# A change to a kernel

A Trainium2 kernel in raw Bass. Each change is traced through the code before it is run; then its result is given, and at the end why.

## The inputs

From the reference program:

~~~python
D_MODEL = 1024
BATCH = 1
SEQ = 512
DEPTH = 2
N_A_LAYERS = DEPTH // 2
N_B_LAYERS = DEPTH - N_A_LAYERS
MLSTM_HEADS = 8
MLSTM_QK_DIM = D_MODEL // 2 // MLSTM_HEADS
MLSTM_V_DIM = D_MODEL // MLSTM_HEADS
MLSTM_CHUNK = 64
MLSTM_SPLITS = [MLSTM_HEADS * MLSTM_QK_DIM, MLSTM_HEADS * MLSTM_QK_DIM, MLSTM_HEADS * MLSTM_V_DIM,
                MLSTM_HEADS * MLSTM_V_DIM, MLSTM_HEADS, MLSTM_HEADS]
MLSTM_IN = sum(MLSTM_SPLITS)
FOX_HEADS = 16
FOX_HEAD_DIM = D_MODEL // FOX_HEADS
FOX_BLOCK = 128
D_FF = 2816
CONV_WIDTH = 3
EPS = 1e-6
GRID_W = 64
CTX_LEN = 256
CHUNK = 128
A_GROUPS = 4
A_W = D_MODEL // 2
A_GROUP_DIM = A_W // A_GROUPS
B_HEAD_DIM = 64
B_W = D_MODEL // 2
B_HEADS = B_W // B_HEAD_DIM
WIN_H = 8
WIN_W = 16
MIX_IN = 2 * A_W + 3 * B_W
MIX_OUT = A_W + B_W
CONV_K = 31
CONV_W = D_MODEL
FFN = 4 * D_MODEL
N_EVEN = (DEPTH + 1) // 2
N_ODD = DEPTH // 2
NEG = -1e30
_drawn_inputs = setup_inputs
def setup_inputs(seed=0):
    out = dict(first_inputs(seed))
    for name, value in second_inputs(seed + 1).items():
        if name != "x":
            out[name + "_2"] = value
    return out
def setup_inputs(seed=0):
    import zlib
    import numpy as np
    out = dict(_drawn_inputs(seed))
    spreads = {}
    factors = {'ctx_2': 7.063,
     'c_ctx_2': 3.069,
     'norm_g_2': 3.366,
     'ln_v_g_2': 8.0,
     'b_sp_2': 7.914,
     'rpb_2': 64.0,
     'b_pw1_2': 35.934,
     'b_dw_2': 26.412,
     'ln_c_g_2': 41.724,
     'ln_c_b_2': 64.0,
     'b_pw2_2': 64.0}
    for name, (base, spread) in spreads.items():
        noise = np.random.default_rng([zlib.crc32(name.encode()), seed]).standard_normal(out[name].shape)
        drawn = base * np.exp(spread * noise) if base else spread * noise
        out[name] = __import__('jax').numpy.asarray(drawn.astype(out[name].dtype))
    for name, factor in factors.items():
        out[name] = (out[name] * factor).astype(out[name].dtype)
    return out
~~~

## The kernel

This version passes the check below. Parts that the changes do not touch are left out, as marked.

~~~python
from contextlib import ExitStack
import concourse.bass as bass
from concourse import mybir
ALU = mybir.AluOpType
ACT = mybir.ActivationFunctionType
AX = mybir.AxisListType
F32 = mybir.dt.float32
F32R = mybir.dt.float32r
P = 128
T = 512
TB = T // P
D = 1024
DT = D // P
CTX = 256
# ... lines 15 to 20 stand in the diff
FF2 = 4096
SLOTS = 4
KC = 4
GC = 256
CONV_K = 31
PAD = CONV_K // 2
# ... lines 27 to 45 left out
VBLOCKS = -(-VROWS // P)
# ... lines 47 to 61 left out
MIX_STAGES = ["m_q0", "m_k0", "m_v0", "m_o0", "m_v1", "m_o1", "m_q1", "m_k1", "m_v2", "m_o2", "m_v3", "m_o3"]
# ... lines 63 to 66 left out
MIX_PAIRS = 4
# ... lines 68 to 71 left out
def linear_plan():
# ... lines 73 to 90 left out
    for name, n, k in stages:
        plan[name] = dict(name=name, groups=n, ktiles=k, chunk=c, group=g)
# ... lines 93 to 95 left out
FILLS = ["pre0", "mlstm", "ffn0", "kv", "pre1", "fox", "ffn1", "ctx", "even", "mix", "mlp0", "odd", "conf", "mlp1"]
FILL = {name: 8 * i for i, name in enumerate(FILLS)}
# ... lines 98 to 108 left out
READY = {name: 8 * i for i, name in enumerate(f for f in FILLS if f not in ("mlstm", "fox", "mix", "conf", "ffn0", "ffn1", "kv", "pre0"))}
HIDDEN = {"f0": 0, "f1": 22, "s0": 44, "s1": 60}
def build(nc, a, out, consts):
    plan, chunks = linear_plan()
    with ExitStack() as ctx:
# ... lines 114 to 134 left out
        S = at("S", 188 * K, [P, 4, T])
# ... lines 136 to 147 left out
        ident = small("ident", [P, P])
# ... lines 149 to 184 left out
        o_tm = at("o_tm", 16 * K, [P, TB, D])
# ... lines 186 to 226 left out
        G = ctx.enter_context(nc.psum_tensor("G", [P, 4, 512], F32))
        M = ctx.enter_context(nc.psum_tensor("M", [P, 4, 512], F32))
# ... lines 229 to 235 left out
        h_lo = sem("h_lo")
# ... lines 237 to 290 left out
        ml = {k: sem(f"ml_{k}") for k in ("bc", "n1", "e", "s", "p", "num", "den", "ss", "z", "f", "y", "t")}
        fx = {k: sem(f"fx_{k}") for k in ("bc", "n0", "s", "m", "e", "p", "t", "pt", "o", "y")}
        na = {k: sem(f"na_{k}") for k in ("s", "m", "e", "p", "t", "pt", "o", "y")}
        (rp_dma, tb_t, tb_r, tb_b, sg_y, nv_t, nv_c, tb_e, ctx_dma, ct_t, ct_c, wsp_dma, sg_t, sg_w, sg_dg, sg_bc, sg_b, sg_v,
         sg_r, sg_n, sg_m, glu_a, cv_d, cv_s, cv_m, cv_t, cv_y, cv_w, cv_pe, cv_v, cv_a, cv_x, cv_h, fin_t, fin_m, fin_c) = [
            sem(k) for k in ("rp_dma tb_t tb_r tb_b sg_y nv_t nv_c tb_e ctx_dma ct_t ct_c wsp_dma sg_t sg_w sg_dg sg_bc sg_b "
                             "sg_v sg_r sg_n sg_m glu_a cv_d cv_s cv_m cv_t cv_y cv_w cv_pe cv_v cv_a cv_x cv_h fin_t fin_m "
                             "fin_c").split()]
# ... lines 299 to 306 left out
        def wait_read(eng, name, g):
            n = group_of(name, g)
            eng.wait_ge(pair_read[n % 2], n // 2 + 1)
        def wait_all_read(eng, name):
            last = plan[name]["groups"] - 1
            wait_read(eng, name, last - 1)
            wait_read(eng, name, last)
# ... lines 314 to 317 left out
        def keep_warm(pe, name):
            for _ in range(WARM.get(name, 0)):
                pe.matmul(M[:, 2, 0:GC], ident[:], VT[:, 0:GC], start=True, stop=True, skip_group_check=True)
        ident4 = ident[:].unsqueeze(1).to_broadcast([P, TB, P])
        def h_ready_wait(eng, name, t):
            eng.wait_ge(h_ready, READY[name] + t + 1)
        def fill_act(act, name, ready, shift, after, n=T, after_upper=None, tiles=range(DT)):
# ... lines 325 to 341 left out
        def fill_dve(dve, name, produce, shift, after, n=T, after_upper=None):
            def low(t):
                if t == KC and after_upper:
                    dve.wait_ge(chunk_used, after_upper)
                dve.wait_ge(h_hi, FILL[name] + t + 1)
# ... lines 347 to 351 left out
                ins.then_inc(h_lo, 1)
            if after:
                dve.wait_ge(chunk_used, after)
            for t in range(DT):
                if FILL[name] + t - 3 > 0:
                    dve.wait_ge(h_lo, FILL[name] + t - 3)
# ... lines 358 to 367 left out
        def squares_act(act, name, src, stage):
            st = plan[stage]
            first = 8 * NORM[name]
            def evacuate(i, p, g):
                if not in_last(stage, g):
                    wait_read(act, stage, g)
                for m in range(2):
# ... lines 375 to 377 left out
                    if in_last(stage, g):
                        if m == 0:
                            act.wait_ge(bank_sum, LAST_SUMS[stage])
                        elif name in PIPED:
# ... lines 382 to 384 left out
                    if name in PIPED and g == 3 and m:
                        act.activation(SQ[:, m, LEFT], src[:, g * 2 + m, LEFT], ACT.Square).then_inc(left_sq, 1)
                        wait_read(act, stage, g)
                        act.activation(SQ[:, m, RIGHT], src[:, g * 2 + m, RIGHT], ACT.Square).then_inc(n_sq, 1)
                        continue
                    act.activation((SQ if g else SA)[:, m:m + 1, :], src[:, ds(g * 2 + m, 1), :],
                                   ACT.Square).then_inc(n_sq, 1)
            return evacuate
        def squared_banks(act, stage, name, p, g):
            for m in range(2):
# ... lines 395 to 397 left out
                if m:
                    act.activation(SQ[:, m, LEFT], G[:, 2 * p + m, LEFT], ACT.Square).then_inc(left_sq, 1)
                    act.activation(SQ[:, m, RIGHT], G[:, 2 * p + m, RIGHT], ACT.Square).then_inc(n_sq, 1)
                else:
                    act.activation(SQ[:, m, :], G[:, 2 * p + m, :], ACT.Square).then_inc(n_sq, 1)
# ... lines 403 to 414 left out
        def norm_act(act, name, src, ready, blocks=TB, scale=1.0 / D):
            i, n = NORM[name], blocks * P
            for t in range(DT if src is not None else 0):
# ... lines 418 to 420 left out
                act.activation(SQ[:, t % 2, 0:n], src[:, t, 0:n], ACT.Square).then_inc(n_sq, 1)
# ... lines 422 to 435 left out
        def unscaled_act(act, name, source, weight, after):
            first = 8 * NORM[name]
            for t in range(DT):
                act.wait_ge(x_ready, RESIDS[source] + t + 1)
                act.wait_ge(n_ss, first + t - 1)
                act.activation(SQ[:, t % 2, :], X[:, t, :], ACT.Square).then_inc(n_sq, 1)
# ... lines 442 to 445 left out
        def stored_squares_act(act, name, source, weight, after, behind):
            for t in range(DT):
# ... lines 448 to 451 left out
                act.activation(squared[:, t, :], X[:, t, :], ACT.Square).then_inc(n_sq, 1)
# ... lines 453 to 458 left out
        def unscaled_dve(dve, name, weight, t):
            dve.wait_ge(h_hi, FILL[name] + t + 1)
            dve.scalar_tensor_tensor(H_lo[:, t, :], X[:, t, :], weight(t), H_hi[:, t, :], ALU.mult,
                                     ALU.subtract).then_inc(h_lo, 1)
# ... lines 463 to 469 left out
        def pre_dve(dve, name, src, gain, shift, after, blocks=TB):
# ... lines 471 to 499 left out
        def split_hi(act, chunk):
            j = chunk % SLOTS
            act.wait_ge(raw_landed[j], 32 * (chunk // SLOTS + 1))
            act.wait_ge(chunk_used, chunk + 1)
            act.activation(w_hi[:, j, :], raw[:, j, :], ACT.Copy).then_inc(hi_done, 1)
        def split_lo(dve, chunk):
# ... lines 506 to 517 stand in the diff
                    yield
                if evacuate:
                    if not last:
                        eng.wait_ge(chunk_used, 2 * n + 6 + (g == 0 and name in PAIRED_FIRST))
                    evacuate(g // 2, n % 2, g)
                    yield
        def in_last(name, g):
            return name in LAST_BANKS and g == plan[name]["groups"] - 1
        def last_bank_wait(eng, name, g, m):
            if m == 0:
                eng.wait_ge(bank_done, LAST_BANKS[name])
            else:
                eng.wait_ge(chunk_used, 2 * group_of(name, g) + 6)
        def held(eng, name, split):
            split(eng, 2 * group_of(name, plan[name]["groups"] - 1) + 5)
        def groups(eng, name, split, evacuate, spare=None):
            finish(group_steps(eng, name, split, evacuate, spare))
# ... lines 535 to 548 left out
        def ffn1_act(act, layer):
# ... lines 550 to 552 left out
            for part in range(3):
                def up(i, p, g):
# ... lines 555 to 568 left out
                    if layer == 1 and part == 2 and g < 4:
                        for t in (2 * g, 2 * g + 1):
                            act.wait_ge(ct_c, t + 1)
                            act.wait_ge(n_ss, 8 * NORM["ctx"] + t - 1)
                            act.activation(ct_sq[:, t % 2, :], ct[:, t, :], ACT.Square).then_inc(n_sq, 1)
                steps = group_steps(act, f"f{layer}_up{part}", split_hi, up)
# ... lines 575 to 579 left out
                if part == 2:
                    act.preload_act_table_set(LN_EXP)
# ... lines 582 to 587 left out
                groups(act, f"f{layer}_down{part}", split_hi,
                       (down, None, squares_act(act, f"fpost{layer}", Y, f"f{layer}_down2"))[part])
        def ffn1_dve(dve, link, layer, spare=None):
            base = HIDDEN[f"f{layer}"]
            cw = ROW["ffn_conv_w"] + 132 * layer
            for part in range(3):
# ... lines 594 to 620 left out
                groups(dve, f"f{layer}_up{part}", split_lo, up,
                       (lambda j: spare(j) if j == 0 else None) if spare and part else None)
# ... lines 623 to 647 left out
                groups(dve, f"f{layer}_down{part}", split_lo, down if part else None, spare)
# ... lines 649 to 687 left out
        def pool_mod(pool):
            pool.wait_ge(h_lo, FILL["pre0"] + 8)
# ... lines 690 to 702 left out
            pool.wait_ge(h_lo, FILL["even"] + 8)
# ... lines 704 to 724 left out
        def mod_columns(pe, layer):
            count = 3 if layer else 4
            pe.wait_ge(mod_e, 4 * layer + count)
            for r in range(count):
                for q in range(4):
                    first = 16 * r + q
                    mm = pe.matmul(M[:, 3, first:first + 13:4], mod_source(r)[:, q * P:q * P + P], ident[:, 0:P:32],
# ... lines 732 to 759 left out
        def mlstm_pe(pe, linear, linear_units, gate_rows, from_h, squares_behind):
            h0 = from_h("pre0")
            mode = {"q": "F", "k": "F", "v": "T", "o": "T"}
            def row_turns():
                pe.wait_ge(row_c, 2)
                for q, r in enumerate((4, 2)):
                    for b in range(TB):
                        mm = pe.transpose(M[:, 3, (q * TB + b) * 8:(q * TB + b) * 8 + 8],
                                          mrows[0:8, r, b * P:b * P + P], ident[0:8, 0:8])
                mm.then_inc(row_t, 1)
            def rows_of(q):
                if q:
                    pe.wait_ge(ml["p"], 8 * q)
                else:
                    pe.wait_ge(log_c, 1)
                for e in range(2):
                    h = 2 * q + e
                    pe.matmul(M[:, e, :], sel_x[0:40, h:h + 1].to_broadcast([40, P]), m_row[:], start=True,
                              stop=True).then_inc(ml["bc"], 1)
            def scores(q, piece):
                if piece == 0:
                    wait_read(pe, f"m_q{q // 2}", 0)
                    wait_read(pe, f"m_k{q // 2}", 0)
                    pe.wait_ge(ml["e"], 8 * q + 7)
                else:
                    pe.wait_ge(ml["p"], 8 * q + (2, 6)[piece - 1])
                for s, col in (((0, 0),), ((1, 0), (3, 3 * P)), ((2, 0),))[piece]:
                    for e in range(2):
                        hs = slice(HP * e, HP * e + HP)
                        mm = pe.matmul(M[:, e, col:col + T - s * P], mK[hs, q, s * P:s * P + P], mQ[hs, q, s * P:T],
                                       start=(col == 0), stop=True, skip_group_check=True)
# ... lines 791 to 819 stand in the diff
                    next(units)
                    pe.wait_ge(setup_c, 2)
                    pe.wait_ge(n_sd, NORM["pre0"] + 1)
                    for b in range(TB):
                        mm = pe.transpose(M[:, 1, b:b + 1], log_row[0:1, b * P:b * P + P], ident[0:1, 0:1])
                    mm.then_inc(log_t, 1)
# ... lines 826 to 833 left out
            work = woven()
            for q in range(MIX_PAIRS):
                for slot, count in enumerate(WOVEN_UNITS[q]):
                    for _ in range(count):
                        next(work)
                    if slot < 3:
                        scores(q, slot)
                    if slot == 3:
                        if q < MIX_PAIRS - 1:
                            rows_of(q + 1)
                        else:
# ... lines 845 to 859 stand in the diff
                g = int(name[3])
                if name[2] == "q":
                    def out(i, p, _):
                        act.activation(two(mQ, g), G[:, 2 * p:2 * p + 2, :], ACT.Copy,
                                       scale=0.125).then_inc(pair_read[p], 1)
                elif name[2] == "k":
                    def out(i, p, _):
                        act.activation(two(mK, g), G[:, 2 * p:2 * p + 2, :], ACT.Copy).then_inc(pair_read[p], 1)
                elif name[2] == "v":
# ... lines 869 to 876 left out
                        one.then_inc(pair_read[p], 1)
                else:
                    def out(i, p, _):
                        for b in range(TB):
                            one = act.activation(o_tm[:, b, g * GC:g * GC + GC], tokens_out(p)[:, b], ACT.Sigmoid,
                                                 scale=token_root[:, b:b + 1])
# ... lines 883 to 889 stand in the diff
            act.wait_ge(log_t, 1)
            act.activation(log_T[:], M[:, 1, 0:TB], ACT.Copy).then_inc(log_c, 1)
            act.wait_ge(log_c, 1)
            act.activation(token_root[:], log_T[:], ACT.Exp, scale=-0.5).then_inc(log_c, 1)
            act.wait_ge(row_d, 1)
            act.activation(mrows[0:8, 2, :], mrows[0:8, 2, :], ACT.Exp).then_inc(row_a, 1)
# ... lines 896 to 902 left out
            def decays(h):
                act.wait_ge(ml["bc"], h + 1)
                act.wait_ge(ml["n1"], h + 1)
                for s in range(TB):
# ... lines 907 to 909 left out
                        one = act.activation(part[:, P:T - s * P], M[:, h % 2, (s + 1) * P:T], ACT.Exp, bias=bias,
                                             scale=-1.0)
                    one.then_inc(ml["e"], 1)
            def squares(h):
                act.wait_ge(ml["num"], h + 1)
# ... lines 915 to 921 stand in the diff
                act.wait_ge(ml["z"], h + 1)
                act.activation(n3[:, h, :], n2[:, h, :], ACT.Ln, scale=1.0 / P).then_inc(ml["f"], 1)
                act.wait_ge(ml["f"], 2 * h + 1)
                act.activation(n3[:, h, :], n3[:, h, :], ACT.Exp, scale=-0.5).then_inc(ml["f"], 1)
            def woven():
                for name in MIX_WOVEN:
                    yield from evacuations(name)
            act.preload_act_table_set(LN_EXP)
# ... lines 930 to 932 left out
            work, taken = woven(), 0
            def follow(q, slot):
                nonlocal taken
                for _ in range(woven_steps(q, slot, 3) - taken):
                    next(work)
# ... lines 938 to 943 stand in the diff
                    factor(h)
# ... lines 945 to 956 stand in the diff
                act.wait_ge(ml["t"], t + 1)
                act.activation(H_hi[:, t, :], turned(t), ACT.Copy, scale=vt("mlstm_norm", t)).then_inc(h_hi, 1)
        def low_turned(dve, tiles):
            for t in tiles:
                dve.wait_ge(h_hi, FILL["mlstm"] + t + 1)
# ... lines 962 to 968 stand in the diff
            dve.wait_ge(n_row, NORM["pre0"] + 1)
            dve.tensor_tensor(mrows[0:8, 1, :], M[32:40, 2, :], root[32:40, :], ALU.mult)
            link(dve.tensor_tensor(mrows[0:8, 5, :], M[96:104, 2, :], root[96:104, :], ALU.mult))
            link(dve.scalar_tensor_tensor(mrows[0:8, 1, :], mrows[0:8, 1, :], b_m[:, 1:2], mrows[0:8, 5, :], ALU.add,
                                          ALU.add))
# ... lines 974 to 984 left out
            keys = lows("m_k0")
# ... lines 986 to 993 left out
            dve.tensor_copy(sel_x[0:32, :], ident[0:32, 0:16])
            dve.tensor_copy(sel_x[32:48, :], ident[32:48, 32:48])
# ... lines 996 to 1001 left out
            finish(lows("m_v0"))
# ... lines 1003 to 1008 left out
            finish(lows("m_o0"))
            finish(lows("m_v1"))
            def masked(h):
                dve.wait_ge(ml["bc"], h + 1)
                if h >= 2:
                    dve.wait_ge(ml["ss"], h - 1)
# ... lines 1015 to 1018 left out
                one.then_inc(ml["n1"], 1)
            masked(0)
            masked(1)
            finish(lows("m_o1"))
            def weighted(h, s, piece, col):
                q, e = h // 2, h % 2
                dve.wait_ge(ml["s"], 3 * q + piece)
                dve.wait_ge(ml["e"], 8 * q + 4 * e + s + 1)
                part = m_part(h, s)
# ... lines 1028 to 1038 stand in the diff
                dve.scalar_tensor_tensor(n2[:, h, :], n1[:, h, :], EPS * P, stat[:, h, 0:4], ALU.mult,
                                         ALU.add).then_inc(ml["z"], 1)
            def output(h):
                dve.wait_ge(ml["f"], 2 * h + 2)
# ... lines 1043 to 1049 stand in the diff
                for name in MIX_WOVEN:
                    yield from lows(name)
            work, taken = woven(), 0
            def follow(q, slot):
                nonlocal taken
                for _ in range(woven_steps(q, slot, 2) - taken):
                    next(work)
                    taken += 1
            for q in range(MIX_PAIRS):
                for piece, parts in ((1, ((0, 0),)), (2, ((1, 0), (3, 3 * P))), (3, ((2, 0),))):
                    for e in range(2):
# ... lines 1061 to 1078 stand in the diff
        WOVEN_STEPS = (8 * 7 - FOX_AHEAD) // 2
        xl_at = [0, P, 3 * P, 6 * P]
        def units_by(step):
            return min(FOX_AHEAD + 2 * (step + 1), 8 * 7)
        def evacuated_by(step, each):
            done = units_by(step) if step >= 0 else FOX_AHEAD
# ... lines 1085 to 1098 left out
        def fox_pe(pe, linear, linear_units, from_h, squares_behind):
            def scores(n):
# ... lines 1101 to 1105 left out
                elif n > FOX_TWICE:
                    pe.wait_ge(fx["m"], 2 * n - 2)
                elif n:
# ... lines 1109 to 1114 left out
            def turn(n, e):
                b = n % TB
                if 2 * n + e:
                    pe.wait_ge(fx["pt"], 2 * n + e)
                pe.wait_ge(fx["p"], 2 * n + e + 1)
                for s in range(b + 1):
                    place = s if e == 0 else b - s
                    mm = pe.transpose(M[:, 2, place * P:place * P + P], probs(e, b)[:, s * P:s * P + P], ident[:])
                mm.then_inc(fx["t"], 1)
# ... lines 1124 to 1134 left out
            def row(h):
                if h == 0:
                    pe.wait_ge(row_c, 5)
                elif h // 2 >= 3:
# ... lines 1139 to 1150 left out
            work = woven()
            next(work)
            next(work)
            wait_all_read(pe, "kv_k")
            scores(0)
            next(work)
            next(work)
            outs = linear_units("x_out", H_hi, H_lo, need=from_h("fox"), behind=squares_behind("post1"), every=1)
            def unit(n):
                if n < WOVEN_STEPS:
                    next(work)
            for n in range(FOX_STEPS):
                q, b = n // TB, n % TB
                if n == WOVEN_STEPS:
                    finish(work)
# ... lines 1166 to 1168 left out
                if n >= 2:
                    turn(n - 2, 0)
# ... lines 1171 to 1173 left out
                if n >= 2:
                    turn(n - 2, 1)
# ... lines 1176 to 1180 left out
            for n in (FOX_STEPS - 2, FOX_STEPS - 1):
                for e in range(2):
                    turn(n, e)
# ... lines 1184 to 1187 left out
        def fox_act(act):
# ... lines 1189 to 1191 left out
            def evacuations(name):
# ... lines 1193 to 1203 left out
                return group_steps(act, name, split_hi, out)
            act.wait_ge(mod_s, 1)
            keys = group_steps(act, "kv_k", split_hi, None)
# ... lines 1207 to 1231 left out
            def turned(n, e):
                q, b = n // TB, n % TB
                if b == 0 and q:
                    act.wait_ge(fx["o"], q)
                act.wait_ge(fx["t"], 2 * n + e + 1)
                act.activation(turned_probs(e, b), M[:, 2, 0:(b + 1) * P].rearrange("p (s n) -> p s n", n=P),
                               ACT.Copy).then_inc(fx["pt"], 1)
# ... lines 1239 to 1244 left out
            act.preload_act_table_set(EXP_TANH)
# ... lines 1246 to 1251 left out
            work, taken = woven(), 0
            for n in range(FOX_STEPS):
                q, b = n // TB, n % TB
                exps(n, 0)
                if n >= 2:
                    turned(n - 2, 0)
                exps(n, 1)
                if n >= 2:
                    turned(n - 2, 1)
                if b < 2 and q < FOX_PAIRS - 1:
                    row(2 * (q + 1) + b)
                for _ in range(evacuated_by(n - 1, 3) - taken):
                    next(work)
                    taken += 1
                if n == WOVEN_STEPS:
                    finish(work)
# ... lines 1268 to 1270 left out
            for e in range(2):
                turned(FOX_STEPS - 2, e)
            mixed(6)
            for e in range(2):
                turned(FOX_STEPS - 1, e)
            mixed(7)
            act.preload_act_table_set(LN_EXP)
        def fox_dve(dve, link):
            def produce(t):
                if t >= KC:
                    dve.wait_ge(h_lo, FILL["pre1"] + t - 3)
                dve.scalar_tensor_tensor(S[:, t % 4, :], X[:, t, :], vt("norm_mix_pre", 8 + t), root, ALU.mult,
                                         ALU.mult).then_inc(h_ready, 1)
            def low(t):
                dve.wait_ge(h_hi, FILL["pre1"] + t + 1)
                dve.tensor_tensor(H_lo[:, t, :], S[:, t % 4, :], H_hi[:, t, :], ALU.subtract).then_inc(h_lo, 1)
# ... lines 1287 to 1289 left out
            lows = group_steps(dve, "kv_k", split_lo, keys_out)
# ... lines 1291 to 1299 left out
            next(lows)
            next(lows)
            next(lows)
# ... lines 1303 to 1307 left out
            next(lows)
            next(lows)
            next(lows)
# ... lines 1311 to 1313 left out
            next(lows)
            next(lows)
            next(lows)
# ... lines 1317 to 1321 left out
            next(lows)
            for t in range(KC, DT):
                low(t)
            finish(lows)
# ... lines 1326 to 1356 left out
            def mixed(t):
                dve.wait_ge(h_hi, FILL["fox"] + t + 1)
                dve.tensor_tensor(H_lo[:, t, :], Y[:, t, :], H_hi[:, t, :], ALU.subtract).then_inc(h_lo, 1)
            masked(0)
            finish(group_steps(dve, "x_q0", split_lo, None))
            masked(1)
            def woven():
                for name in FOX_STAGES[1:]:
                    yield from group_steps(dve, name, split_lo, None)
            work, taken = woven(), 0
            for n in range(FOX_STEPS):
# ... lines 1368 to 1378 left out
                for _ in range(evacuated_by(n - 2, 2) - taken):
                    next(work)
                    taken += 1
                if n == WOVEN_STEPS + 1:
                    finish(work)
# ... lines 1384 to 1415 left out
        def bias_rows_pe(pe):
            pe.wait_ge(rp_dma, 64)
            pe.transpose(M[:, 2, 0:120], rp[:], ident[0:120, 0:120]).then_inc(tb_t, 1)
# ... lines 1419 to 1442 left out
        def gating_turns(pe):
            pe.wait_ge(wsp_dma, 16)
            for g in range(4):
                mm = pe.transpose(M[:, 2, g * P:g * P + P], S[:, 0, g * P:g * P + P], ident[:])
# ... lines 1447 to 1501 left out
        def near_pe(pe, linear, linear_units, from_h, squares_behind):
            even = from_h("even")
            def scores(n):
# ... lines 1505 to 1510 left out
                elif n > NEAR_TWICE:
                    pe.wait_ge(na["m"], 2 * n - 2)
                elif n:
# ... lines 1514 to 1524 left out
            def turn(n, e):
                b = n % TB
                if 2 * n + e:
                    pe.wait_ge(na["pt"], 2 * n + e)
                pe.wait_ge(na["p"], 2 * n + e + 1)
                for s in range(4):
                    col = (s + 2 * (b == 0)) % 4 * P
                    mm = pe.transpose(M[:, 2, s * P:s * P + P], nL[e][b][:, col:col + P], ident[:])
                mm.then_inc(na["t"], 1)
# ... lines 1534 to 1558 left out
            for g in range(2):
                wait_read(pe, "n_v", g)
                for b in range(TB):
                    for m in range(2):
                        col = GC * (b % 2) + P * m
                        mm = pe.transpose(M[:, 2 * g + b // 2, col:col + P], nVF[:, 2 * g + m, b * P:b * P + P], ident[:])
# ... lines 1565 to 1573 left out
            work = woven()
            next(work)
# ... lines 1576 to 1578 left out
            next(work)
            outs = linear_units("n_out", H_hi, H_lo, need=from_h("mix"), behind=squares_behind("mlp0"), every=1)
            for n in range(NEAR_STEPS):
                q, b = n // TB, n % TB
                if n == 6:
                    finish(work)
                if NEAR_UNITS[n]:
                    next(work)
                if b == 2 and q:
                    values(q - 1)
                if n >= 2:
                    turn(n - 2, 0)
                for _ in range(NEAR_UNITS[n] - 1):
                    next(work)
                if n in (10, 11, 13, 15):
                    next(outs)
                if n >= 2:
                    turn(n - 2, 1)
# ... lines 1597 to 1599 left out
            for n in (NEAR_STEPS - 2, NEAR_STEPS - 1):
                for e in range(2):
                    turn(n, e)
# ... lines 1603 to 1606 left out
        def near_act(act):
            def evacuations(name):
# ... lines 1609 to 1620 left out
                return group_steps(act, name, split_hi, out)
# ... lines 1622 to 1634 left out
            def turned(n, e):
                q, b = n // TB, n % TB
                if b == 0 and q:
                    act.wait_ge(na["o"], q)
                act.wait_ge(na["t"], 2 * n + e + 1)
                act.activation(nPT[e][:, :, b * P:b * P + P], M[:, 2, :].rearrange("p (s n) -> p s n", n=P),
                               ACT.Copy).then_inc(na["pt"], 1)
# ... lines 1642 to 1649 left out
            act.preload_act_table_set(LN_EXP)
# ... lines 1651 to 1654 left out
            groups(act, "n_v", split_hi, values_out)
# ... lines 1656 to 1669 left out
            work, taken = woven(), 0
            for n in range(NEAR_STEPS):
                exps(n, 0)
                if n >= 2:
                    turned(n - 2, 0)
                exps(n, 1)
                if n >= 2:
                    turned(n - 2, 1)
                for _ in range(near_by(n - 1, 3) - taken):
                    next(work)
                    taken += 1
                if n == 8:
                    finish(work)
# ... lines 1683 to 1685 left out
            for e in range(2):
                turned(NEAR_STEPS - 2, e)
            mixed(6)
            for e in range(2):
                turned(NEAR_STEPS - 1, e)
            mixed(7)
        def near_dve(dve, link):
            gating_stats(dve, link)
            groups(dve, "n_v", split_lo, None)
            gating_centred(dve, link)
            finish(group_steps(dve, "n_q0", split_lo, None))
# ... lines 1697 to 1701 left out
            finish(group_steps(dve, "n_k0", split_lo, None))
# ... lines 1703 to 1725 left out
            def mixed(t):
                dve.wait_ge(h_hi, FILL["mix"] + t + 1)
                dve.tensor_tensor(H_lo[:, t, :], Y[:, t, :], H_hi[:, t, :], ALU.subtract).then_inc(h_lo, 1)
            def woven():
                for name in ("n_q1", "n_k1"):
                    yield from group_steps(dve, name, split_lo, None)
            work, taken = woven(), 0
            for n in range(NEAR_STEPS):
# ... lines 1734 to 1741 left out
                for _ in range(near_by(n - 2, 2) - taken):
                    next(work)
                    taken += 1
                if n == 8:
                    finish(work)
# ... lines 1747 to 1753 left out
        def add_to_x(dve, link, name, mod, first, behind=None, spare=None, norm=None):
            def evacuate(i, p, g):
# ... lines 1756 to 1777 left out
            groups(dve, name, split_lo, evacuate, spare)
        def ffn2_act(act, layer, then):
            for part in range(4):
# ... lines 1781 to 1786 left out
                groups(act, f"s{layer}_up{part}", split_hi, up)
                if part == 3:
                    act.preload_act_table_set(LN_EXP)
                    if layer == 0:
                        mod_rows(act, 1, range(3))
                groups(act, f"s{layer}_down{part}", split_hi,
                       squares_act(act, then, X, f"s{layer}_down3") if part == 3 else None)
        def ffn2_dve(dve, link, layer):
            modulation = modulation_steps(dve, link, 1) if layer == 0 else iter(())
            def spare(j):
                next(modulation, None)
            for part in range(4):
# ... lines 1799 to 1804 left out
                groups(dve, f"s{layer}_up{part}", split_lo, up, spare)
# ... lines 1806 to 1808 left out
                add_to_x(dve, link, f"s{layer}_down{part}", mods[layer], 40,
                         f"s{layer}_down{part - 1}" if part else ("n_out", "p_2")[layer], spare,
# ... lines 1811 to 1893 left out
        def second_act(act):
# ... lines 1895 to 1900 left out
            def squared(t):
# ... lines 1902 to 1904 left out
                act.activation(even_sq[:, t % 2, :] if t else even_sum[:], X[:, t, :], ACT.Square).then_inc(n_sq, 1)
# ... lines 1906 to 1933 left out
            for r in range(COPIES):
                act.activation(quarter_ident[quarter(r), :], ident[quarter(r), quarter(r)], ACT.Copy).then_inc(cv_h, 1)
# ... lines 1936 to 1974 left out
            last = group_of("p_1", DT - 1)
            act.wait_ge(chunk_used, 2 * last + 6)
# ... lines 1977 to 1980 left out
            for t in range(DT):
                act.wait_ge(cv_m, t + 1)
                act.activation(conf_squared[:, t, :], Y[:, t, :], ACT.Square).then_inc(n_sq, 1)
# ... lines 1984 to 2006 left out
        def plain(act, name, dst, src=None, func=ACT.Copy, scale=1.0, then=None):
            def evacuate(i, p, g):
# ... lines 2009 to 2016 left out
        def second_dve(dve, link):
            lows = group_steps(dve, "c_v", split_lo, None)
# ... lines 2019 to 2077 left out
            last = group_of("p_1", DT - 1)
            dve.wait_ge(chunk_used, 2 * last + 6)
# ... lines 2080 to 2093 left out
            def low(t):
                dve.wait_ge(h_hi, FILL["conf"] + t + 1)
                dve.tensor_tensor(H_lo[:, t, :], Y[:, t, :], H_hi[:, t, :], ALU.subtract).then_inc(h_lo, 1)
# ... lines 2097 to 2120 left out
        def vector_loads(eng, found, landed):
            for name, n, r, m in found:
                names = " ".join("abcd"[:len(a[name].shape)])
                flat = a[name].rearrange(f"{names} -> ({names})").rearrange("(r p) -> r p", p=P)
                eng.dma_start(v_rows[r % P:r % P + m, r // P, :], flat[n:n + m, :]).then_inc(landed, 16)
# ... lines 2126 to 2128 left out
        def _(sp):
# ... lines 2130 to 2142 left out
            def load_stage(name, source):
                st = plan[name]
                if name in PAIRED_FIRST:
                    for n in range(4):
                        chunk = 2 * group_of(name, 0) + n
                        k1 = min(KC, st["ktiles"] - KC * (n // 2))
                        sp.wait_ge(lo_done, chunk + 1)
                        load_chunk(source(n % 2)[:, KC * (n // 2):KC * (n // 2) + k1], chunk % SLOTS, k1)
                for g in range(2 if name in PAIRED_FIRST else 0, st["groups"]):
                    src = source(g)
                    for j in range(2):
                        chunk = 2 * group_of(name, g) + j
                        k1 = min(KC, st["ktiles"] - KC * j)
                        sp.wait_ge(lo_done, chunk + 1)
# ... lines 2157 to 2217 left out
        def _(pe):
# ... lines 2219 to 2222 left out
            def first_two(name, hi, lo, need, order, between=None, mode="F"):
                base, tiles = 2 * group_of(name, 0), plan[name]["ktiles"]
                waited = set()
                for g, t in order:
# ... lines 2227 to 2229 left out
                    chunk = base + 2 * (t // KC) + g
                    c, p = chunk % SLOTS, group_of(name, g) % 2
                    if t % KC == 0:
                        pe.wait_ge(lo_done, chunk + 5)
# ... lines 2234 to 2318 left out
            def from_h(fill):
                return lambda t: pe.wait_ge(h_lo, FILL[fill] + t + 1)
# ... lines 2321 to 2375 left out
            def pre_need(t):
# ... lines 2377 to 2382 left out
                pe.wait_ge(h_lo, FILL["pre0"] + t + 1)
            pe.wait_ge(i_dma, 16)
            pe.wait_ge(v0_dma, 16 * len(FIRST_VECTORS))
            pe.transpose(G[:, 0, 0:FIRST_ROWS], v_rows[0:FIRST_ROWS, 0, :],
                         ident[0:FIRST_ROWS, 0:FIRST_ROWS]).then_inc(setup_t, 1)
# ... lines 2388 to 2403 left out
            for r in list(range(1, VBLOCKS)) + [0]:
                bank, col = 1 + 2 * ((r - 1) % VBLOCKS // 4), (r - 1) % VBLOCKS % 4 * P
# ... lines 2406 to 2465 left out
        def _(act):
            vector_loads(act, FIRST_VECTORS, v0_dma)
            act.dma_start(ident[:], consts["ident"]).then_inc(i_dma, 16)
# ... lines 2469 to 2473 left out
            for t in range(DT):
# ... lines 2475 to 2480 left out
                act.activation(SQ[:, t % 2, :] if t else SA[:, 0, :], X[:, t, :], ACT.Square).then_inc(n_sq, 1)
# ... lines 2482 to 2532 left out
        def _(dve):
# ... lines 2534 to 2557 left out
            def spare(j):
# ... lines 2559 to 2598 left out
            lows = group_steps(dve, "c_k", split_lo, None)
# ... lines 2600 to 2608 left out
def finish(steps):
    for _ in steps:
        pass
class Chain:
    def __init__(self, engine, semaphore):
        self.engine, self.semaphore, self.n = engine, semaphore, 0
# ... lines 2615 to 2660 left out
~~~

## The check

Each version is built for the chip and then run in the instruction-level simulator with its race detector on. The run must end, and the outputs must be finite and agree with the reference within bounds. A version can fail by a data race, a semaphore race, a deadlock, NaN or inf, wrong values, a read of memory that it has not written, or a refusal by the build. The simulator fills memory that was never written with NaN and refuses most reads of bytes that still belong to an earlier tile.

## Change 1, to the kernel above

~~~diff
--- before.py
+++ after.py
@@ -15,6 +15,7 @@
 EPS = 1e-6
 LN_EXP = "natural_log_exp_and_others"
 EXP_TANH = "exp_and_others"
+SIGMOID = "sigmoid_and_others"
 NEG = -1e30
 FF1 = 2816
 FF1_T = FF1 // P
@@ -506,12 +507,12 @@
             j = chunk % SLOTS
             dve.wait_ge(hi_done, chunk + 1)
             dve.tensor_tensor(w_lo[:, j, :], raw[:, j, :], w_hi[:, j, :], ALU.subtract).then_inc(lo_done, 1)
-        def group_steps(eng, name, split, evacuate, spare=None):
+        def group_steps(eng, name, split, evacuate, spare=None, late=False):
             for g in range(plan[name]["groups"]):
                 n = group_of(name, g)
                 last = name in LAST_BANKS and g == plan[name]["groups"] - 1
                 for chunk in (2 * n + 4, 2 * n + 5):
-                    if chunk < chunks and not (last and chunk % 2):
+                    if chunk < chunks and not ((last or late) and chunk % 2):
                         split(eng, chunk)
                     if spare:
                         spare(chunk % 2)
@@ -791,29 +792,21 @@
                 mm.then_inc(ml["s"], 1)
             def values(h):
                 pe.wait_ge(ml["p"], 8 * (h // 2) + 7 + h % 2)
-                if h:
+                if 0 < h < 2 * MIX_PAIRS - 1:
                     pe.wait_ge(ml["y"], h)
                 wait_read(pe, f"m_v{h // 2}", 0)
                 for b in range(TB):
                     for s in range(b + 1):
-                        mm = pe.matmul(M[:, 2 + b // 2, (b % 2) * (P + 1):(b % 2 + 1) * (P + 1)],
+                        mm = pe.matmul(M[:, value_bank(h) + b // 2, (b % 2) * (P + 1):(b % 2 + 1) * (P + 1)],
                                        m_part(h, s)[:, (b - s) * P:(b - s) * P + P], mV[:, s, h, :],
                                        start=(b % 2 == 0 and s == 0), stop=(b % 2 == 1 and s == b),
                                        skip_group_check=True)
                 mm.then_inc(ml["num"], 1)
-            def turn(t, bank):
+            def turn(t):
                 pe.wait_ge(ml["y"], t + 1)
                 for b in range(TB):
-                    mm = pe.transpose(bank[:, b * P:b * P + P], o_tm[:, b, t * P:t * P + P], ident[:])
+                    mm = pe.transpose(turned(t)[:, b * P:b * P + P], o_tm[:, b, t * P:t * P + P], ident[:])
                 mm.then_inc(ml["t"], 1)
-            def early_turns(first):
-                for t in (first, first + 1):
-                    if t < 4:
-                        wait_read(pe, f"m_o{3 - t // 2 % 2}", 0)
-                        wait_read(pe, f"m_v3", 0)
-                    else:
-                        pe.wait_ge(h_lo, FILL["mlstm"] + t - 3)
-                    turn(t, G[:, t % 4, :])
             for name in MIX_FIRST[1:]:
                 units = linear_units(name, H_hi, H_lo, mode[name[2]], need=h0)
                 if name == "m_k0":
@@ -845,15 +838,24 @@
                             finish(work)
                         values(2 * q)
                         if q == MIX_PAIRS - 1:
-                            early_turns(0)
-                            early_turns(2)
-                            early_turns(4)
+                            wait_read(pe, "m_v3", 0)
+                            turn(0)
+                            turn(1)
                     if slot == 4:
                         values(2 * q + 1)
+            wait_read(pe, "m_o3", 0)
+            turn(2)
+            turn(3)
             def out_need(t):
-                if t in (2, 5):
-                    turn(6 + (t == 5), M[:, int(t == 5), :])
-                pe.wait_ge(h_lo, FILL["mlstm"] + (6 if t < 6 else t + 1))
+                if t == 1:
+                    pe.wait_ge(ml["y"], 7)
+                    turn(4)
+                    turn(5)
+                if t == 4:
+                    pe.wait_ge(ml["y"], 8)
+                    turn(6)
+                    turn(7)
+                pe.wait_ge(h_lo, FILL["mlstm"] + max(t, 1) + 1)
             linear("m_out", H_hi, H_lo, need=out_need, behind=squares_behind("post0"))
         def mlstm_act(act):
             def evacuations(name):
@@ -883,7 +885,7 @@
                         one.then_inc(pair_read[p], 1)
                         if g:
                             act.preload_act_table_set(LN_EXP)
-                return group_steps(act, name, split_hi, out)
+                return group_steps(act, name, split_hi, out, late=name == "m_o3")
             finish(evacuations("m_q0"))
             keys = evacuations("m_k0")
             next(keys)
@@ -915,7 +917,7 @@
                 act.wait_ge(ml["den"], h + 1)
                 for b in range(TB):
                     one = act.activation(m_part(h, 0)[:, b * P:b * P + P],
-                                         M[:, 2 + b // 2, (b % 2) * (P + 1):(b % 2) * (P + 1) + P], ACT.Square,
+                                         M[:, value_bank(h) + b // 2, (b % 2) * (P + 1):(b % 2) * (P + 1) + P], ACT.Square,
                                          accum_out=stat[:, h, b:b + 1])
                 one.then_inc(ml["ss"], 1)
             def factor(h):
@@ -938,6 +940,9 @@
                     taken += 1
             for q in range(MIX_PAIRS):
                 follow(q, 2)
+                if q == MIX_PAIRS - 1:
+                    act.preload_act_table_set(SIGMOID)
+                    finish(work)
                 for e in range(2):
                     h = 2 * q + e
                     squares(h)
@@ -945,12 +950,13 @@
                     if q < MIX_PAIRS - 1:
                         decays(h + 2)
                         follow(q, 3 + e)
-                    elif e == 0:
-                        finish(work)
-                        fill_turned(act, range(0, 6))
-            fill_turned(act, range(6, 8))
+                    else:
+                        fill_turned(act, range(4 * e, 4 * e + 4))
+            held(act, "m_o3", split_hi)
+        def value_bank(h):
+            return 0 if h == 2 * MIX_PAIRS - 1 else 2
         def turned(t):
-            return G[:, t % 4, :] if t < 6 else M[:, t - 6, :]
+            return (G[:, 2], G[:, 3], G[:, 0], G[:, 1], M[:, 2], M[:, 3], M[:, 0], M[:, 1])[t]
         def fill_turned(act, tiles):
             for t in tiles:
                 act.wait_ge(chunk_used, used_after("m_o3"))
@@ -962,7 +968,7 @@
                 dve.scalar_tensor_tensor(H_lo[:, t, :], turned(t), vt("mlstm_norm", t), H_hi[:, t, :], ALU.mult,
                                          ALU.subtract).then_inc(h_lo, 1)
         def mlstm_dve(dve, link, spare):
-            lows = lambda name: group_steps(dve, name, split_lo, None, None if name == "m_q0" else spare)
+            lows = lambda name: group_steps(dve, name, split_lo, None, None if name == "m_q0" else spare, name == "m_o3")
             finish(lows("m_q0"))
             dve.wait_ge(c_dma, 64)
             dve.wait_ge(g_mm, 1)
@@ -1028,11 +1034,12 @@
                 dve.tensor_tensor(part, M[:, e, col:col + T - s * P], part, ALU.mult).then_inc(ml["p"], 1)
             def denominators(h):
                 dve.wait_ge(ml["num"], h + 1)
-                den = M[:, 2:4, P:2 * P + 2:P + 1]
+                den = M[:, value_bank(h):value_bank(h) + 2, P:2 * P + 2:P + 1]
                 d2 = n1[:, h, :].rearrange("p (a b) -> p a b", a=2)
                 least = gates_T[:, 1, :, h].rearrange("p (a b) -> p a b", a=2)
                 link(dve.scalar_tensor_tensor(d2, den, -1.0, least, ALU.mult, ALU.max))
                 dve.tensor_tensor(d2, den, d2, ALU.max).then_inc(ml["den"], 1)
+            def spread(h):
                 dve.wait_ge(ml["den"], h + 1)
                 link(dve.tensor_tensor(n1[:, h, :], n1[:, h, :], n1[:, h, :], ALU.mult))
                 dve.wait_ge(ml["ss"], h + 1)
@@ -1043,7 +1050,7 @@
                 wait_read(dve, f"m_o{h // 2}", 0)
                 for b in range(TB):
                     y = o_tm[:, b, h * P:h * P + P]
-                    one = dve.scalar_tensor_tensor(y, M[:, 2 + b // 2, (b % 2) * (P + 1):(b % 2) * (P + 1) + P],
+                    one = dve.scalar_tensor_tensor(y, M[:, value_bank(h) + b // 2, (b % 2) * (P + 1):(b % 2) * (P + 1) + P],
                                                    n3[:, h, b:b + 1], y, ALU.mult, ALU.mult)
                 one.then_inc(ml["y"], 1)
             def woven():
@@ -1061,18 +1068,23 @@
                         for s, col in parts:
                             weighted(2 * q + e, s, piece, col)
                     follow(q, piece - 1)
+                if q == MIX_PAIRS - 1:
+                    finish(work)
                 for e in range(2):
                     h = 2 * q + e
                     denominators(h)
+                    if q == MIX_PAIRS - 1 and e == 1:
+                        low_turned(dve, range(2, 4))
+                    spread(h)
                     if q < MIX_PAIRS - 1:
                         masked(h + 2)
                     output(h)
                     if q < MIX_PAIRS - 1:
                         follow(q, 3 + e)
                     elif e == 0:
-                        finish(work)
-                        low_turned(dve, range(0, 6))
-            low_turned(dve, range(6, 8))
+                        low_turned(dve, range(0, 2))
+            low_turned(dve, range(4, 8))
+            held(dve, "m_o3", split_lo)
         FOX_AHEAD = 4
         FOX_PAIRS = FOX_HEADS // 2
         FOX_STEPS = TB * FOX_PAIRS
~~~

### Trace

1. The hunks in order.
- Constant `SIGMOID` for a table set.
- `group_steps` gains `late`, which skips the odd split chunk.
- `mlstm_pe`: `values(7)` moves to banks `value_bank(7)`, drops its `ml["y"]` wait. `turn(t)` targets `turned(t)`. `early_turns` goes.
- `mlstm_pe` tail: turns 0,1 follow `values(6)`, turns 2,3 follow `values(7)`, turns 4 to 7 sit in `out_need`.
- `evacuations` passes `late` for `m_o3`.
- `squares` reads `value_bank`.
- `mlstm_act` loop: preload, earlier `finish(work)`, fills 0-3 and 4-7, `held`; new `value_bank`, new `turned` table over G and M.
- `lows` passes `late` for `m_o3`.
- `denominators` is split, with `spread`; `output` reads `value_bank`.
- `mlstm_dve` loop: earlier `finish(work)`, lows 0-1, 2-3, 4-7, then `held`.

2. `late`. With n the group of `m_o3`, the steps consider chunks 2n+4 and 2n+5. The first splits; the second is skipped on both engines, and the yields stay, so step counts hold. `held(act, "m_o3", split_hi)` and `held(dve, "m_o3", split_lo)` split 2*group+5 = 2n+5 last. The next stage, `m_out` group n+1, starts with split 2n+6. Chunks therefore remain consecutive for `hi_done` and `lo_done`. `m_out` group 0 uses 2n+2 and 2n+3, split during `m_v3`, which is not late. Only the second half of `m_out` group 1 needs 2n+5.

3. Which G pair belongs to which stage? `MIX_STAGES` ends v2, o2, v3, o3, so o2 and o3 share a pair and v3 has the other. The base parity stands in lines left out. The former turns into G[:,0:2] waited for `m_o3`, and those into G[:,2:4] waited only for `m_o2` and `m_v3`. A passing version with o3 in banks 2,3 would have overwritten unread sums there, so o3 is in G0,1 and v3 in G2,3. The new turns match: 0,1 into G2,G3 after `wait_read(pe, "m_v3", 0)`, and 2,3 into G0,G1 after `wait_read(pe, "m_o3", 0)`. The act copies of o3 may still run in G0,1 during turn 0; those are other banks, and the Trainium skill's PSUM page says different banks do not collide.

4. `values(7)` in M0,M1 without the `ml["y"]` wait. Who used these banks last? `scores(3, …)`, read by `weighted`. Each q gives eight `ml["p"]` increments, and `values(7)` waits for 8*3+7+1 = 32, so every score is read. The decay reads by ScalarE are covered: `weighted` waits `ml["e"]` up to 24+4+3+1 = 32 before those increments. Head 6 meanwhile lies in M2,M3. For h=1..6 the wait stays (h=6 waits y>=6). `value_bank(7)=0` is used by all printed readers: denominators, squares and output.

5. Turns 4,5 into M2,M3. `out_need(1)` waits `ml["y"]` 7. That increment is `output(6)`, which waits `ml["f"]`, after `ml["z"]`, after `ml["ss"]`, so the square reads and the denominator read of head 6 are done. Turns 6,7 into M0,M1 wait y>=8, the same chain for head 7. Each `turn(t)` also waits y>=t+1, so its `o_tm` columns are finished; o3 columns are guarded by `wait_read(dve, f"m_o{h // 2}", 0)`.

6. Does `m_out` overwrite turned tiles? Its group 0 is n+1, pair 1, G2,G3. `out_need(0)` waits h_lo >= base+2, so both low reads of tiles 0 and 1 are done, and each followed the ScalarE fill via `h_hi`. Group 1 writes G0,G1, holding tiles 2,3. If groups run one after another, group 0 has reached t=7 and h_lo base+8 first. Could `linear` interleave two groups? Its body is left out; the interleaved path is the separate `first_two`, and the call here is `linear("m_out", …)`. Nothing printed pairs `m_out`. Its `behind` sums need a finished group, hence come after all turned reads of M too.

7. Deadlock, ScalarE. At q=3 `finish(work)` precedes `squares(6)`. It needs PE to finish v3 and o3; PE does that in its own `finish(work)` before `values(6)`. PE needs the splits of chunks 2n and 2n+1, which VectorE does in its o2 steps, at latest in its `finish(work)` after the last `weighted` piece. Those pieces need scores (s up to 12), and PE's last scores wait p>=30, already given by piece 2. No wait points back to `squares(6)`. Any `spare` steps ran before the first low in the former version as well, where PE could not pass `out_need(0)` until then.

8. The tail by hand. PE: values(6), turns 0,1, values(7), turns 2,3, then `m_out` t=0. ScalarE: squares(6), factor(6), fill 0-3, squares(7), factor(7), fill 4-7, held. VectorE: denominators(6), spread(6), output(6), low 0-1, denominators(7), low 2-3, spread(7), output(7), low 4-7, held.
Fill 2 needs turn 2, which follows values(7); that needs p=32 and the read of `m_v3`, which PE has already waited for. `squares(7)` needs den 8, given before low 2-3. Low 2-3 needs fills 2,3, given before `squares(7)`. `spread(7)` needs ss 8. Fill 4 needs turn 4, at t=1 of PE, reached with h_lo base+2 and y 7: both precede. Low 4 needs fill 4. Turn 6 at t=4 comes after h_lo base+4 at t=3, all given, and y 8, given by `output(7)` before low 4. Then t=4 waits base+5, up to base+8 at t=7. Every wait is met by an earlier item.

9. H_hi rewrite while o3 still reads it? `fill_turned` waits `chunk_used` for `used_after("m_o3")`; lows follow `h_hi`. The `h_hi` and `h_lo` order stays 0..7 on a single engine each.

10. `spread(h)` begins with the existing `dve.wait_ge(ml["den"], h + 1)`, so n1 is visible even with the lows between. Squares overwrite `m_part(7,0)` only after `ml["num"]` 8, when PE has read it.

11. Tables. `SIGMOID` is loaded before Copy and Sigmoid work; the Trainium skill's ScalarE page says copy is in every set and lists this set by name. The o3 evacuation reloads `LN_EXP` through `if g:`, before Ln and Exp in `factor`.

12. Names and operands. `value_bank` and `turned` are defined in the scope of `build` and called later, when the engine bodies run. `G[:, 2]` is a [P,512] view, later sliced by columns; fp32 transposes into PSUM are unchanged in kind. VectorE has one PSUM tensor input in each changed instruction.

13. Weighing. No fault was found. The riskiest access is `m_out` group 0 writing G2,G3 over tiles 0,1 while tiles 2,3 are still unread in G0,G1; `pe.wait_ge(h_lo, FILL["mlstm"] + max(t, 1) + 1)` closes it, provided `linear` takes groups in sequence. The forecast is that the version passes.

Verdict before the run: it passes the check (chance of passing: 86 in 100).

### Result

The version failed with a data race.

~~~text
PsumBankConflict: PSUM bank conflict (core 0): PE WRITE(G) and the earlier Activation READ(G) both use PSUM bank 2, partitions 0-31, and nothing orders them: the earlier instruction is Activation instruction #184 and engine PE is only synchronized with Activation instructions through #182.
Prior Instruction I-15183 : ACT Activation out=[dt.float32@o_tm_104_set+1792:[[4096, 128], [1, 256]]] in=[dt.float32@G_set+1280:[[2048, 128], [1, 256]], 0, dt.float32@token_root_74_set+1:[[4, 128], [1, 1]], 0] func=ActivationFunctionType.Sigmoid 
Current Instruction I-2679 :  PE Matmult wait:S[ml_y]>=1 out=[dt.float32@G_set+1024:[[2048, 128], [1, 128]]] in=[dt.float32@ident_65_set:[[128, 128], [1, 128]], dt.float32@o_tm_104_set:[[4096, 128], [1, 128]]] start_tensor_calc=True stop_tensor_calc=True is_transpose=True tile_size=(128, 128) tile_position=(0, 0) 
~~~

## Trying a fix

The message sets a PE transpose writing `G_set+1024`, bank 2, against a Sigmoid reading `G_set+1280`, also bank 2. The Sigmoid's `o_tm` offset 1792 is 1024 + 768, so b is 1 and g is 3: it evacuates `m_o3`. Thus `m_o3` lies in G2,G3 and `m_v3` in G0,G1. Step 3 inferred the reverse, overlooking that the old `early_turns(0)` had waited for both stages before `early_turns(2)`. The new `turned` table sends `turn(0)` to `G[:, 2]` after only `wait_read(pe, "m_v3", 0)`. A repair must match turns to those waits. Swapping the waits would leave tiles 2,3 in G0,G1, which `m_out` group 0, likely the next pair, overwrites after waiting only for tiles 0,1. Swapping the table's pairs mends both.

~~~diff
--- before.py
+++ after.py
@@ -957,5 +957,5 @@
             return 0 if h == 2 * MIX_PAIRS - 1 else 2
         def turned(t):
-            return (G[:, 2], G[:, 3], G[:, 0], G[:, 1], M[:, 2], M[:, 3], M[:, 0], M[:, 1])[t]
+            return (G[:, 0], G[:, 1], G[:, 2], G[:, 3], M[:, 2], M[:, 3], M[:, 0], M[:, 1])[t]
         def fill_turned(act, tiles):
             for t in tiles:
~~~

Turns 0 and 1 now enter G0,G1, which the `m_v3` wait frees, and turns 2 and 3 enter G2,G3 after the `m_o3` wait. PE, ScalarE and VectorE all use `turned`, so they stay consistent. `m_out` group 0 likely writes G0,G1 after tiles 0 and 1 are read. No count or space changes. The remaining risk is a hidden fault in `linear` or the tail's order, which the first failure could have masked; a pass is likely. Chance of passing: 87 in 100.

The patched version passed the check.

The run confirms that the race is gone and that nothing else in this check fails; the patched version was not run on a chip. The patch cures the fault: each turn enters banks whose stage its wait covers, with no wait added and no overlap given up. That `m_out` group 0 takes G0,G1 rests on left-out plan lines, and the rejected swap of the waits was not run.

## Why change 1 failed

The deciding rule is on the Trainium skill's PSUM page: a TensorE write and a ScalarE read in one bank and quadrant must be ordered, whatever the columns. The page measures a breach as `PSUM_COLLISION` with wrong data. Here turn 0 can also overwrite `m_o3` sums not yet read, so a chip could give wrong results. Before the change, PE's program order carried the first two waits to every later turn.

The trace in hindsight. Step 3 failed: "o3 is in G0,1 and v3 in G2,3". The old code proves no parity, because its first call already held back the turns that followed.

A count was available. `MIX_STAGES` lists 12 stages, each apparently one group, as `wait_read(..., 0)` suggests. If `m_q0` is group 0, `m_v3` is 10 and `m_o3` is 11, so `n % 2` gives `m_o3` pair 1. The plan's stage list is left out; the message confirms the pair.

Step 6 and the riskiest access named in step 13 inherit the error; step 2 counts chunks only and does not rest on the pair. By the same count `m_out` group 0 is 12, pair 0. In the failing version it would then write G0,G1 over tiles 2,3 while `out_need(0)` waits only for the lows of tiles 0,1: a likely second race, which the run never reached. In the patched version those banks hold tiles 0,1, so that wait fits. Step 13's "No fault was found" therefore fell.

To carry over. When a change reassigns PSUM banks behind per-stage read waits, number the stages to get each one's bank pair and see that a wait at or before each write, in the writing engine's stream, covers the reads of the stage whose sums stand in that bank; do not infer the pair from old waits, since an earlier wait on the same engine's stream may have covered the later writes.
